# A change to a kernel

A Trainium2 kernel in Tile for eight cores. Each change is traced through the code before it is run; then its result is given, and at the end why.

## The inputs

From the reference program:

~~~python
D_MODEL = 1024
BATCH = 1
SEQ = 256
DEPTH = 2
N_ATTN = (DEPTH + 1) // 2
N_LRU = DEPTH // 2
N_DENSE = (DEPTH + 1) // 2
N_MOE = DEPTH // 2
N_HEADS = 8
HEAD_DIM = D_MODEL // N_HEADS // 2
V_DIM = 2 * HEAD_DIM
Q_BLOCK = 128
SCALE = HEAD_DIM ** -0.5
NEG_INF = -1e30
NUM_BUCKETS = 32
MAX_EXACT = NUM_BUCKETS // 2
MAX_DISTANCE = 128
D_RNN = 1280
N_LRU_BLOCKS = 10
LRU_BLOCK = D_RNN // N_LRU_BLOCKS
CONV_WIDTH = 4
LRU_C = 8.0
D_FF = 2816
N_EXPERTS = 8
TOP_K = 2
D_FF_EXPERT = 3584
NORM_EPS = 1e-6
SUBLN_EPS = 1e-5
kernel_name = "hybrid_diffattn_rglru_moe"
~~~

The reference program's inputs, by name, type and shape, before any split over the cores:

~~~text
x: bfloat16 [1, 256, 1024]
norm_mix: bfloat16 [2, 1024]
norm_ffn: bfloat16 [2, 1024]
norm_final: bfloat16 [1024]
rel_bias: bfloat16 [32, 8]
attn_w_qkv: bfloat16 [1, 1024, 3072]
attn_w_o: bfloat16 [1, 1024, 1024]
attn_lambda_q1: bfloat16 [1, 64]
attn_lambda_k1: bfloat16 [1, 64]
attn_lambda_q2: bfloat16 [1, 64]
attn_lambda_k2: bfloat16 [1, 64]
attn_subln: bfloat16 [1, 128]
lru_w_in: bfloat16 [1, 1024, 2560]
lru_conv_w: bfloat16 [1, 4, 1280]
lru_conv_b: bfloat16 [1, 1280]
lru_gate_a_w: bfloat16 [1, 10, 128, 128]
lru_gate_a_b: bfloat16 [1, 1280]
lru_gate_x_w: bfloat16 [1, 10, 128, 128]
lru_gate_x_b: bfloat16 [1, 1280]
lru_lambda: bfloat16 [1, 1280]
lru_w_out: bfloat16 [1, 1280, 1024]
ffn_w_gate: bfloat16 [1, 1024, 2816]
ffn_w_up: bfloat16 [1, 1024, 2816]
ffn_w_down: bfloat16 [1, 2816, 1024]
moe_router: bfloat16 [1, 1024, 8]
moe_w_gate: bfloat16 [1, 8, 1024, 3584]
moe_w_up: bfloat16 [1, 8, 1024, 3584]
moe_w_down: bfloat16 [1, 8, 3584, 1024]
~~~

## The kernel

This version passes the check below. Parts that the changes do not touch are left out, as marked.

~~~python
import math
import ml_dtypes
import numpy as np
import concourse.bass as bass
from concourse import mybir
f32 = mybir.dt.float32
f16 = mybir.dt.float16
bf = mybir.dt.bfloat16
i32 = mybir.dt.int32
u32 = mybir.dt.uint32
AF = mybir.ActivationFunctionType
ALU = mybir.AluOpType
AX = mybir.AxisListType
ET = mybir.EngineType
ALL = [list(range(8))]
DEPTH = 3
W8 = ("core_a", "core_b", "hbm")
PAIR = ("core_a", "core_b")
AG = "R p f -> S p R f"
def input_shard_spec():
    return {
        "rel_bias": (None, W8),
# ... lines 23 to 34 left out
def _bucket_onehot():
    m = np.arange(384)
    n = 255 - m
    nn = np.maximum(n, 0)
    nf = np.maximum(nn, 1).astype(np.float32)
    large = 16 + (np.log(nf / np.float32(16)) / np.float32(math.log(8.0)) * np.float32(16)).astype(np.int32)
    large = np.minimum(large, 31)
    b = np.where(n < 0, 32, np.where(nn < 16, nn, large))
    oh = np.zeros((33, 384), ml_dtypes.bfloat16)
    oh[b, m] = 1.0
    return oh
def _gather(tc, pairs):
    with tc.collective(replica_groups=ALL, shared_outs=[e for e, _ in pairs], sems=len(pairs)) as cc:
        sems = cc.sems
        incs = [cc.remote_dma_broadcast_einops(e, m, remote_sem=s, repeat=AG) for (e, m), s in zip(pairs, sems)]
        for (e, _), s, i in zip(pairs, sems, incs):
            cc.wait_inc(s, i, acquire=[e])
def _alltoall(tc, pairs):
    with tc.collective(replica_groups=ALL, shared_outs=[e for e, _ in pairs], sems=len(pairs)) as cc:
        sems = cc.sems
        incs = [cc.remote_dma_broadcast_einops(e, m, remote_sem=s, rearrange="R p S f -> S p R f") for (e, m), s in zip(pairs, sems)]
        for (e, _), s, i in zip(pairs, sems, incs):
            cc.wait_inc(s, i, acquire=[e])
def kernel(tc, ins, outs, tap=None):
    with tc.manual_schedule(engines={ET.PE, ET.Activation, ET.DVE, ET.SP, ET.Pool}):
        _body(tc, ins, outs, tap)
def _body(tc, ins, outs, tap):
    nc = tc.nc
    S, V, A, T, G = nc.sync, nc.vector, nc.scalar, nc.tensor, nc.gpsimd
    out = outs[0]
    def stt(o, i0, sc, i1, op0, op1, **k):
        return V.scalar_tensor_tensor(out=o, in0=i0, scalar=sc, in1=i1, op0=op0, op1=op1, **k)
    def dump(pool, ap, n):
        ob = pool.tile([128, n], bf, name="ob")
        V.tensor_copy(ob[:], ap)
        S.dma_start(out=out[0:128, 0:n], in_=ob[:])
    NT = [4 if l % 2 == 0 else 3 for l in range(8)]
    wgm, wum, wdm = {}, {}, {}
    DEP = mybir.DependencyInfo(mybir.DependencyClass.Sync, mybir.DependencyReason.DATA)
    issued = []
    def bulk(o, i, gate=None):
        d = S.dma_start(out=o, in_=i)
        if gate is not None:
            tc.add_manual_dep(d.ins, gate.ins.name, DEP, reason="behind an exchange")
        if len(issued) >= DEPTH:
            tc.add_manual_dep(d.ins, issued[-DEPTH].ins.name, DEP, reason="shallow queue")
        issued.append(d)
    pending = []
    def pump(n, gate=None):
        for j in range(min(n, len(pending))):
            bulk(*pending.pop(0), gate=gate if j < DEPTH else None)
    def load_expert(pool, l):
# ... lines 87 to 90 left out
        wgm[l] = pool.tile([128, 8, n], bf, name="wgm%d" % l, tag="wgm%d" % g)
        wum[l] = pool.tile([128, 8, n], bf, name="wum%d" % l, tag="wum%d" % g)
        wdm[l] = pool.tile([128, NT[l], 1024], bf, name="wdm%d" % l, tag="wdm%d" % g)
# ... lines 94 to 101 left out
    with tc.sbuf_pool(name="keep", bufs=1) as keep, tc.psum_pool(name="jp", bufs=1) as jp:
        wz = keep.tile([128, 512], bf, name="wz")
        V.memset(wz[:], 0.0)
        jk = jp.tile([128, 512], f32, name="jk")
        def warm(n):
            for _ in range(n):
                T.matmul(jk[:], lhsT=wz[:, 0:128], rhs=wz[:], start=True, stop=True)
        NEARLY = 5
        with tc.sbuf_pool(name="pre", bufs=1) as pre:
            idf = keep.tile([128, 128], f32, name="idf")
            G.memset(idf[:], 1.0)
            G.affine_select(out=idf[:], in_=idf[:], pattern=[[-1, 128]], compare_op=ALU.is_equal, fill=0.0, base=0, channel_multiplier=1)
            rbv = pre.tile([33, 1], bf, name="rbv")
            V.memset(rbv[32:33, :], -1e30)
            onef = keep.tile([128, 128], f32, name="onef")
            V.memset(onef[:], 1.0)
            oneb = keep.tile([128, 128], bf, name="oneb")
            V.memset(oneb[:], 1.0)
            n05 = keep.tile([128, 2], f32, name="n05")
            V.memset(n05[:], -0.5)
            idb = keep.tile([128, 128], bf, name="idb")
            V.tensor_copy(idb[:], idf[:])
            idh = keep.tile([128, 128], f16, name="idh")
            V.tensor_copy(idh[:], idf[:])
            io = keep.tile([128, 512], f16, name="io")
            G.iota(io[:], pattern=[[1, 512]], base=0, channel_multiplier=0, allow_small_or_imprecise_dtypes=True)
            iof = keep.tile([128, 8], f32, name="iof")
            G.iota(iof[:], pattern=[[1, 8]], base=0, channel_multiplier=0, allow_small_or_imprecise_dtypes=True)
            tri = keep.tile([128, 128], bf, name="tri")
# ... lines 131 to 133 left out
            oh = pre.tile([33, 384], bf, name="oh")
            x_sb = keep.tile([128, 2, 1024], bf, name="x_sb", tag="x3all")
            rows0 = pre.tile([8, 128], bf, name="rows0")
# ... lines 137 to 147 left out
            wqkv = pre.tile([128, 8, 3, 128], bf, name="wqkv")
# ... lines 149 to 151 left out
            rows = pre.tile([20, 128], bf, name="rows")
            xo = pre.tile([128, 2, 128], bf, name="xo")
            lam4 = pre.tile([1, 4, 64], bf, name="lam4")
# ... lines 155 to 159 left out
            cols0 = pre.tile([128, 8], f32, name="cols0")
            cols = keep.tile([128, 20], f32, name="cols")
            x1T = pre.tile([128, 256], f32, name="x1T")
            x2T = pre.tile([128, 256], f32, name="x2T")
            oT_all = pre.tile([128, 8, 256], f16, name="oT_all", tag="xa")
            xall_f = pre.tile([128, 8, 256], f16, name="xall_f", tag="xb")
            sall_f = pre.tile([128, 8, 2], f32, name="sall_f")
            sall_l = pre.tile([128, 8, 2], f32, name="sall_l")
            dgc = pre.tile([128, 2, 4, 128], f16, name="dgc")
            xpad = pre.tile([128, 2, 260], f16, name="xpad")
            norm_at = {}
            def finish_norm(pool, sall, tag):
                s2 = pool.tile([128, 2], f32, name="s2_" + tag)
                norm_at[tag] = V.tensor_reduce(out=s2[:], in_=sall.rearrange("p r h -> p h r"), axis=AX.X, op=ALU.add)
                V.tensor_scalar(out=s2[:], in0=s2[:], scalar1=1.0 / 1024, scalar2=1e-6, op0=ALU.mult, op1=ALU.add)
                r = pool.tile([128, 2], f32, name="r_" + tag)
                G.tensor_tensor(out=r[:], in0=s2[:], in1=n05[:], op=ALU.pow)
                return r
            def spread(pool, ps, r, tag):
                d = pool.tile([128, 2, 128], f32, name="d_" + tag)
                for h in range(2):
                    V.tensor_scalar_mul(d[:, h, :], idf[:], r[:, h:h + 1])
                for h in range(2):
                    T.matmul(ps[:, h * 128:(h + 1) * 128], lhsT=onef[:], rhs=d[:, h, :], start=True, stop=True)
            tl = keep.tile([128, 2], f32, name="tl")
            def preload(func):
                A.activation(tl[:, 0:1], onef[:, 0:1], func)
            def sumsq(pool, ps, xT, tag):
                sq = pool.tile([128, 256], bf, name="sq_" + tag)
                A.activation(sq[:], xT, AF.Square)
                for h in range(2):
                    T.matmul(ps[:, h:h + 1], lhsT=sq[:, h * 128:h * 128 + 128], rhs=oneb[:, 0:1], start=True, stop=True)
                st = pool.tile([128, 2], f32, name="st_" + tag)
                norm_at["st_" + tag] = V.tensor_copy(st[:], ps[:, 0:2])
                return st
            with tc.psum_pool(name="ps0", bufs=1) as ps0, tc.sbuf_pool(name="at", bufs=1) as at:
                warm(5)
                gp = ps0.tile([1, 384], f32, name="gp", tag="m")
                T.matmul(gp[:], lhsT=rbv[:], rhs=oh[:], start=True, stop=True)
                gb = at.tile([1, 384], bf, name="gb")
                V.tensor_copy(gb[:], gp[:])
                bias = at.tile([128, 384], bf, name="bias")
# ... lines 202 to 205 left out
                par_t = keep.tile([128, 1], f32, name="par_t")
                par = par_t[:]
                wo = pre.tile([128, 8, 128], bf, name="wo")
                bulk(wo[:], ins["attn_w_o"][0].rearrange("(k p) f -> p k f", p=128))
                wgu = [keep.tile([128, 8, 384], bf, name="wgu%d" % j, tag=("wgm5", "wum5")[j]) for j in range(2)]
# ... lines 211 to 213 left out
                wd = keep.tile([128, 3, 1024], bf, name="wd", tag="wdm5")
                bulk(wd[:, 0:2, :], ins["ffn_w_down"][0, 0:256, :].rearrange("(t p) f -> p t f", p=128))
                bulk(wd[0:96, 2, :], ins["ffn_w_down"][0, 256:352, :])
                win = pre.tile([128, 8, 4, 128], bf, name="win")
# ... lines 218 to 220 left out
                gxw = pre.tile([128, 2, 2, 128], bf, name="gxw")
                bulk(gxw[:, :, 0, :], ins["lru_gate_a_w"][0, bass.ds(blk0, 2)].rearrange("b p f -> p b f"))
                bulk(gxw[:, :, 1, :], ins["lru_gate_x_w"][0, bass.ds(blk0, 2)].rearrange("b p f -> p b f"))
                wout = pre.tile([128, 10, 128], bf, name="wout")
                bulk(wout[:], ins["lru_w_out"][0].rearrange("(k p) f -> p k f", p=128))
                gf1 = keep.tile([128, 128], bf, name="gf1")
                S.dma_start(out=gf1[:], in_=ins["norm_ffn"][1:2, :].to_broadcast([128, 128]))
                gfo = keep.tile([128, 128], bf, name="gfo")
                S.dma_start(out=gfo[:], in_=ins["norm_final"][:].unsqueeze(0).to_broadcast([128, 128]))
                S.dma_start(out=par, in_=pti[bass.ds(par_s, 1), :].to_broadcast([128, 1]))
                rt = pre.tile([128, 8], bf, name="rt")
# ... lines 232 to 234 left out
                ss = at.tile([128, 2], f32, name="ss")
                junk = at.tile([128, 2, 1024], bf, name="junk")
                pc = ps0.tile([128, 8], bf, name="pc", tag="m")
# ... lines 238 to 241 left out
                xT_ps = [ps0.tile([128, 4, 256], bf, name="xT_ps%d" % i) for i in range(2)]
                xgT = at.tile([128, 8, 256], f16, name="xgT")
# ... lines 244 to 247 left out
                t0 = at.tile([128, 2], f32, name="t0")
                V.tensor_scalar(out=t0[:], in0=ss[:], scalar1=1.0 / 1024, scalar2=1e-6, op0=ALU.mult, op1=ALU.add)
                r0 = at.tile([128, 2], f32, name="r0")
# ... lines 251 to 261 left out
                q_ps = [ps0.tile([128, 256], f32, name="q_ps%d" % t) for t in range(2)]
                qT = at.tile([128, 2, 256], f16, name="qT")
                for k in range(8):
                    T.matmul(q_ps[0][:], lhsT=wqkv[:, k, 0, :], rhs=xgT[:, k, :], start=k == 0, stop=k == 7)
                rB = ps0.tile([128, 256], f32, name="rB", tag="xT_ps0")
                spread(at, rB, r0, "a")
                lp = at.tile([1, 2, 64], f32, name="lp")
                V.tensor_tensor(out=lp[:], in0=lam4[:, 0::2, :], in1=lam4[:, 1::2, :], op=ALU.mult)
                ls = at.tile([1, 2], f32, name="ls")
                V.tensor_reduce(out=ls[:], in_=lp[:], axis=AX.X, op=ALU.add)
                le = at.tile([1, 2], f32, name="le")
                A.activation(le[:], ls[:], AF.Exp)
                rBs = at.tile([128, 256], f32, name="rBs")
# ... lines 275 to 279 left out
                v_ps = ps0.tile([128, 2, 128], f32, name="v_ps", tag="xT_ps1")
                v = at.tile([128, 2, 128], f16, name="v")
                for k in range(8):
                    T.matmul(v_ps[:, 0, :], lhsT=xgT[:, k, 0:128], rhs=wqkv[:, k, 2, :], start=k == 0, stop=k == 7)
                RNG = [(0, 128), (128, 384)]
                sc = ps0.tile([128, 2, 512], f32, name="sc")
# ... lines 286 to 292 left out
                nl = at.tile([1, 1], f32, name="nl")
                stt(nl[:], le[:, 1:2], -0.2, le[:, 0:1], ALU.add, ALU.subtract)
                nl_ps = ps0.tile([128, 1], f32, name="nl_ps", tag="m")
                T.matmul(nl_ps[:], lhsT=onef[0:1, :], rhs=nl[:], start=True, stop=True)
                nlb = at.tile([128, 1], f32, name="nlb")
                for k in range(8):
                    T.matmul(v_ps[:, 1, :], lhsT=xgT[:, k, 128:256], rhs=wqkv[:, k, 2, :], start=k == 0, stop=k == 7)
                mx = [at.tile([128, 2], f32, name="mx%d" % i) for i in range(2)]
                sm = [at.tile([128, 2], f32, name="sm%d" % i) for i in range(2)]
                p_sb = [at.tile([128, 2, hi - lo], f16, name="p_sb%d" % lo) for lo, hi in RNG]
                oT = at.tile([128, 256], f16, name="oT")
# ... lines 304 to 311 left out
                pc1 = ps0.tile([128, 20], bf, name="pc1", tag="m")
# ... lines 313 to 315 left out
                BL = [[0], [0, 1]]
                a_sb = [at.tile([128, 128 * (1 + q)], f16, name="a_sb%d" % q) for q in range(2)]
                aT = [at.tile([128, 1 + q, 128], f16, name="aT%d" % q) for q in range(2)]
                on = [at.tile([128, 128], f16, name="on%d" % q) for q in range(2)]
                oj = [at.tile([128, 128], f32, name="oj%d" % q) for q in range(2)]
                tmp = [{nm: at.tile([128, 1], f32, name="t_%s%d" % (nm, q)) for nm in ("rs", "cf", "e0", "so", "to", "ro")} for q in range(2)]
                warm(2)
                def mix(q):
                    s0, t_ = sm[q][:, 0:1], tmp[q]
                    V.reciprocal(t_["rs"][:], sm[q][:, 1:2])
                    stt(t_["cf"][:], s0, nlb[:], t_["rs"][:], ALU.mult, ALU.mult)
                    stt(a_sb[q][:], p_sb[q][:, 1, :], t_["cf"][:], p_sb[q][:, 0, :], ALU.mult, ALU.add)
                    stt(t_["e0"][:], s0, 1e-5 / 0.64, s0, ALU.mult, ALU.mult)
                    for b_ in BL[q]:
                        T.transpose(aT_ps[q][:, b_, :], a_sb[q][:, b_ * 128:b_ * 128 + 128], idh[:])
                def weigh(q):
                    V.tensor_copy(aT[q][:], aT_ps[q][:])
                    for b_ in BL[q]:
                        T.matmul(o_ps[q][:], lhsT=aT[q][:, b_, :], rhs=v[:, b_, :], start=b_ == 0, stop=b_ == q)
                    A.activation(oj[q][:], o_ps[q][:], AF.Square, accum_out=tmp[q]["so"][:])
                def root(q):
                    stt(tmp[q]["to"][:], tmp[q]["so"][:], 1.0 / 128 / 0.64, tmp[q]["e0"][:], ALU.mult, ALU.add)
                    G.tensor_tensor(out=tmp[q]["ro"][:], in0=tmp[q]["to"][:], in1=n05[:, 0:1], op=ALU.pow)
                def scaled(q):
                    V.tensor_scalar_mul(on[q][:], o_ps[q][:], tmp[q]["ro"][:])
                    T.transpose(oT_ps[q][:], on[q][:], idh[:])
                def put(q):
                    return V.tensor_scalar_mul(oT[:, q * 128:q * 128 + 128], oT_ps[q][:], cols[:, 3:4])
                V.tensor_copy(cols[:], pc1[:])
                aT_ps = [ps0.tile([128, 1 + q, 128], f16, name="aT_ps%d" % q, tag=("q_ps0", "m")[q]) for q in range(2)]
                o_ps = [ps0.tile([128, 128], f32, name="o_ps%d" % q, tag=("q_ps1", "xT_ps1")[q]) for q in range(2)]
                mix(0)
                weigh(0)
                oT_ps = [ps0.tile([128, 128], f16, name="oT_ps%d" % q, tag=("xT_ps0", "q_ps0")[q]) for q in range(2)]
# ... lines 350 to 361 left out
                xo_ps = ps0.tile([128, 256], bf, name="xo_ps", tag="m")
# ... lines 363 to 365 left out
                xoT = at.tile([128, 256], f32, name="xoT")
                V.tensor_copy(xoT[:], xo_ps[:])
                xoTg = at.tile([128, 256], f32, name="xoTg")
                V.tensor_scalar_mul(xoTg[:], xoT[:], cols[:, 1:2])
                spl = pre.tile([128, 2], f32, name="spl")
                t2 = pre.tile([128, 2], f32, name="t2")
# ... lines 372 to 379 left out
                hb = pre.tile([128, 4], f32, name="hb")
                V.tensor_scalar_mul(hb[:], cols[:, 4:8], 0.5)
                rtg = pre.tile([128, 16], f32, name="rtg")
                x1_ps = ps0.tile([128, 256], f32, name="x1_ps", tag="xT_ps0")
                for k in range(8):
                    T.matmul(x1_ps[:], lhsT=wo[:, k, :], rhs=oT_all[:, k, :], start=k == 0, stop=k == 7)
                xg1 = pre.tile([128, 256], f16, name="xg1")
# ... lines 387 to 390 left out
                sp_ps = ps0.tile([128, 2], f32, name="sp_ps", tag="m")
# ... lines 392 to 397 left out
                sp4 = pre.tile([128, 2], f32, name="sp4")
                nsp4 = pre.tile([128, 2], f32, name="nsp4")
                V.tensor_scalar_mul(sp4[:], spl[:], 4.0)
                V.tensor_scalar_mul(nsp4[:], spl[:], -4.0)
                x1Tg = pre.tile([128, 256], f32, name="x1Tg")
                V.tensor_scalar_mul(x1Tg[:], x1T[:], cols[:, 0:1])
            with tc.psum_pool(name="ps1", bufs=1, reuse_waits="tile") as ps1, tc.sbuf_pool(name="ff", bufs=1, reuse_waits="tile") as ff:
                rf = ps1.tile([128, 256], f32, name="rf")
                rfs = ff.tile([128, 256], f32, name="rfs")
                dn = [ps1.tile([128, 2, 256], f32, name="dn%d" % i) for i in range(4)]
                aT_f = ff.tile([128, 3, 256], f16, name="aT_f")
                dT = ff.tile([128, 8, 256], f16, name="dT")
                HW = [128, 128, 96]
                gu_f = {}
                def up_f(t):
                    gu_f[t] = ps1.tile([128, 2, 256], f32, name="gu_f%d" % t, tag="gu_f%d" % (t % 2))
                    w = HW[t]
                    for j in range(2):
                        for k in range(8):
                            T.matmul(gu_f[t][0:w, j, :], lhsT=wgu[j][:, k, t * 128:t * 128 + w], rhs=xall_f[:, k, :], start=k == 0, stop=k == 7)
                def act_f(t):
                    w = HW[t]
                    tg, tu, sg = [ff.tile([128, 256], f32, name="%s%d" % (nm, t)) for nm in ("tg", "tu", "sgf")]
                    V.tensor_tensor(out=tg[0:w], in0=gu_f[t][0:w, 0, :], in1=rfs[0:w], op=ALU.mult)
                    A.activation(sg[0:w], tg[0:w], AF.Silu)
                    V.tensor_tensor(out=tu[0:w], in0=gu_f[t][0:w, 1, :], in1=rfs[0:w], op=ALU.mult)
                    V.tensor_tensor(out=aT_f[0:w, t, :], in0=tu[0:w], in1=sg[0:w], op=ALU.mult)
                def down_f(t):
                    w = HW[t]
                    for k in range(8):
                        T.matmul(dn[k // 2][:, k % 2, :], lhsT=wd[0:w, t, k * 128:k * 128 + 128], rhs=aT_f[0:w, t, :], start=t == 0 and k % 2 == 0, stop=t == 2 and k % 2 == 1)
# ... lines 429 to 441 left out
                for i in range(4):
                    dT_at = (A.copy if i % 2 else V.tensor_copy)(dT[:, 2 * i:2 * i + 2, :], dn[i][:])
                dall = pre.tile([128, 8, 256], f16, name="dall", tag="xc")
                _alltoall(tc, [(dall[:], dT[:])])
                pump(1, dT_at)
# ... lines 447 to 450 left out
                x2_ps = ps1.tile([128, 256], f32, name="x2_ps", tag="gu_f0")
                for k in range(8):
                    T.matmul(x2_ps[:], lhsT=idh[:], rhs=dall[:, k, :], start=k == 0, stop=k == 7)
                xg2 = pre.tile([128, 256], f16, name="xg2")
# ... lines 455 to 458 left out
                sp2_ps = ps1.tile([128, 2], f32, name="sp2_ps", tag="gu_f1")
                st2 = sumsq(pre, sp2_ps, x2T[:], "l")
                pump(8, norm_at["st_l"])
                preload(AF.Exp)
                xall_l = pre.tile([128, 8, 256], f16, name="xall_l", tag="xa")
                _gather(tc, [(xall_l[:], xg2[:]), (sall_l[:], st2[:])])
                x2o_ps = ps1.tile([128, 2, 128], f32, name="x2o_ps", tag="rf")
                for h in range(2):
                    T.transpose(x2o_ps[:, h, :], x2T[:, h * 128:h * 128 + 128], idf[:])
                x2o = keep.tile([128, 2, 128], f32, name="x2o")
                V.tensor_copy(x2o[:], x2o_ps[:])
                warm(9)
            with tc.psum_pool(name="ps2", bufs=1, reuse_waits="tile") as ps2, tc.sbuf_pool(name="lr", bufs=1, reuse_waits="tile") as lr:
                def t22(nm, dt=f32):
                    return lr.tile([128, 2, 256], dt, name=nm)
                y, xc = t22("y", f16), t22("xc", f16)
                ta, ti, av, a2, tz, hs, gg, g2 = [t22(n) for n in ("ta", "ti", "av", "a2", "tz", "hs", "gg", "g2")]
                yall = [pre.tile([128, 8, 256], f16, name="yall%d" % b, tag=("xb", "xc")[b]) for b in range(2)]
                rb = ps2.tile([128, 256], f32, name="rb")
                rbs = lr.tile([128, 256], f32, name="rbs")
                xb_ps = [ps2.tile([128, 256], f32, name="xb_ps%d" % i) for i in range(2)]
                gt_ps = [ps2.tile([128, 256], f32, name="gt_ps%d" % i) for i in range(2)]
                cv_ps = [ps2.tile([128, 256], f32, name="cv_ps%d" % i) for i in range(2)]
                r2 = finish_norm(lr, sall_l[:], "l")
                load_expert(keep, 5)
                def proj(ps, j, ks):
                    for k in ks:
                        T.matmul(ps[:], lhsT=win[:, k, j, :], rhs=xall_l[:, k, :], start=k == 0, stop=k == 7)
                def pad(b_):
                    V.tensor_tensor(out=xpad[:, b_, 3:259], in0=xb_ps[b_][:], in1=rbs[:], op=ALU.mult)
                def conv(b_):
                    for j in range(4):
                        T.matmul(cv_ps[b_][:], lhsT=dgc[:, b_, j, :], rhs=xpad[:, b_, j:j + 256], start=j == 0, stop=j == 3)
                    A.activation(xc[:, b_, :], cv_ps[b_][:], AF.Identity, bias=cols[:, 10 + b_:11 + b_])
                gx_ps = [[None, None], [None, None]]
                def gates(b_):
                    for j in range(2):
                        gx_ps[b_][j] = ps2.tile([128, 256], f32, name="gx%d%d" % (b_, j), tag="%s_ps%d" % (("xb", "cv")[j], b_))
                        T.matmul(gx_ps[b_][j][:], lhsT=gxw[:, b_, j, :], rhs=xc[:, b_, :], start=True, stop=True)
# ... lines 498 to 506 left out
                gates(0)
                proj(gt_ps[0], 0, range(2))
                conv(1)
# ... lines 510 to 513 left out
                for b_ in range(2):
                    A.activation(ta[:, b_, :], gx_ps[b_][0][:], AF.Tanh, scale=0.5, bias=hb[:, b_:b_ + 1])
                    A.activation(av[:, b_, :], ta[:, b_, :], AF.Exp, scale=nsp4[:, b_:b_ + 1], bias=nsp4[:, b_:b_ + 1])
                    A.activation(tz[:, b_, :], ta[:, b_, :], AF.Tanh, scale=sp4[:, b_:b_ + 1], bias=sp4[:, b_:b_ + 1])
                    A.activation(ti[:, b_, :], gx_ps[b_][1][:], AF.Tanh, scale=0.5, bias=hb[:, 2 + b_:3 + b_])
                def a_part(b_):
                    V.tensor_tensor(out=a2[:, b_, :], in0=av[:, b_, :], in1=av[:, b_, :], op=ALU.mult)
                    stt(tz[:, b_, :], a2[:, b_, :], 1.0, tz[:, b_, :], ALU.add, ALU.mult)
                def g_part(b_):
                    V.tensor_tensor(out=gg[:, b_, :], in0=gt_ps[b_][:], in1=rbs[:], op=ALU.mult)
                    V.tensor_tensor(out=g2[:, b_, :], in0=gg[:, b_, :], in1=gg[:, b_, :], op=ALU.mult)
                    stt(g2[:, b_, :], g2[:, b_, :], 1.0 / 0.044715, gg[:, b_, :], ALU.add, ALU.mult)
                    A.activation(g2[:, b_, :], g2[:, b_, :], AF.Tanh, scale=0.044715 * math.sqrt(2.0 / math.pi))
# ... lines 527 to 546 left out
                x3T_ps = ps2.tile([128, 256], f32, name="x3T_ps", tag="xb_ps0")
                x3_ps = ps2.tile([128, 2, 128], f32, name="x3_ps", tag="cv_ps0")
# ... lines 549 to 555 left out
                x3T = lr.tile([128, 256], f32, name="x3T")
                V.tensor_tensor(out=x3T[:], in0=x3T_ps[:], in1=x2T[:], op=ALU.add)
                sq3 = lr.tile([128, 256], bf, name="sq3")
                A.activation(sq3[:], x3T[:], AF.Square)
                preload(AF.Silu)
                lg_ps = ps2.tile([128, 2, 17], f32, name="lg_ps", tag="xb_ps1")
# ... lines 562 to 565 left out
                st3 = lr.tile([128, 34], f32, name="st3")
                V.tensor_copy(st3[:], lg_ps[:].rearrange("p a f -> p (a f)"))
                x3o = keep.tile([128, 2, 128], f32, name="x3o")
# ... lines 569 to 571 left out
                x3g = keep.tile([128, 256], f16, name="x3g")
                x3g_at = V.tensor_tensor(out=x3g[:].rearrange("p (a f) -> p a f", a=2), in0=x3o[:], in1=gf1[:].unsqueeze(1).to_broadcast([128, 2, 128]), op=ALU.mult)
                x3all = keep.tile([128, 8, 256], f16, name="x3all", tag="x3all")
                st3all = keep.tile([128, 8, 34], f32, name="st3all")
                _gather(tc, [(st3all[:], st3[:]), (x3all[:], x3g[:])])
                warm(8)
        with tc.sbuf_pool(name="mo", bufs=1, reuse_waits="tile") as mo, tc.psum_pool(name="ps3", bufs=1, reuse_waits="tile") as ps3:
            sgs = [mo.tile([128, 256], bf, name="sg%d" % i) for i in range(2)]
            ybs = [mo.tile([128, 8, 256], f16, name="yb%d" % i) for i in range(2)]
            gus = [ps3.tile([128, 2, 256], f32, name="gu%d" % i) for i in range(3)]
# ... lines 582 to 587 left out
            lg = mo.tile([128, 2, 8], f32, name="lg")
            V.tensor_reduce(out=lg[:], in_=sv[:, :, bass.ds(par_s * 8, 8), :], axis=AX.X, op=ALU.add)
            rr = mo.tile([128, 2], f32, name="rr")
# ... lines 591 to 595 left out
            m8 = mo.tile([128, 2, 8], f32, name="m8")
            i8 = mo.tile([128, 2, 8], u32, name="i8")
            oh2 = mo.tile([128, 2, 2, 8], f32, name="oh2")
            M = mo.tile([128, 2, 8], bf, name="M")
# ... lines 600 to 603 left out
            i8f = mo.tile([128, 2, 2], f32, name="i8f")
# ... lines 605 to 608 left out
            pos_ps = ps3.tile([128, 3, 8], f32, name="pos_ps", tag="dp0")
# ... lines 610 to 615 left out
            rM = mo.tile([128, 2, 8], f32, name="rM")
            V.tensor_tensor(out=rM[:], in0=M[:], in1=rr[:].unsqueeze(2).to_broadcast([128, 2, 8]), op=ALU.mult)
            pos = mo.tile([128, 3, 8], f32, name="pos")
            V.tensor_copy(pos[:], pos_ps[:])
            cnt = pos[:, 2, :]
            regi = mo.tile([1, 16], i32, name="regi")
            V.tensor_scalar_max(regi[:, 0:8], cnt[0:1], 1.0)
            P = [mo.tile([128, 2, 256], bf, name="P%d" % l, tag="P%d" % (l % 2)) for l in range(8)]
            def build_p(l):
                for h in range(2):
                    V.tensor_scalar(out=P[l][:, h, :], in0=io[:, 0:256], scalar1=pos[:, h, l:l + 1], scalar2=rM[:, h, l:l + 1], op0=ALU.is_equal, op1=ALU.mult)
                    yield
            for _ in build_p(0):
                pass
            pairc = mo.tile([128, 4], f32, name="pairc")
            base = mo.tile([128, 4], f32, name="base")
# ... lines 632 to 635 left out
            off = mo.tile([128, 2, 8], f32, name="off")
# ... lines 637 to 640 left out
            V.tensor_copy(regi[:, 8:16], off[0:1, 0, :])
            for _ in build_p(1):
                pass
            Y = mo.tile([128, 8, 768], f16, name="Y")
            xg = [mo.tile([128, 8, 256], bf, name="xgm%d" % l, tag="xgm%d" % (l % 2)) for l in range(8)]
            ac = [mo.tile([128, 4, 256], bf, name="ac%d" % l, tag="ac%d" % (l % 2)) for l in range(8)]
            sT = [T.shape_register(i) for i in range(3)]
            sA = [A.shape_register(i) for i in range(6)]
            def load(eng, i, lo, hi):
                return nc.s_assert_within(eng.value_load(regi[0:1, i:i + 1]), lo, hi, skip_runtime_bounds_check_because="counts of 256 tokens, at least 1, and their sums below 512")
            def set_n(l):
                n = load(T, l, 1, 256)
                T.move_shape([sT[l % 3]], [[(1, n)]])
                n = load(A, l, 1, 256)
                A.move_shape([sA[l % 3]], [[(1, n)]])
                A.move_shape([sA[3 + l % 3]], [[(1, n), (256, 2)]])
            def gather(l, kp):
                s = sT[l % 3]
                gp = ps3.tile([128, 2, 256], f32, name="gp%d_%d" % (l, kp), tag="ga%d" % (kp % 2))
                for j in range(2):
                    k = 2 * kp + j
                    for h in range(2):
                        T.matmul(gp[:, j, :].shape_from_register(s), lhsT=x3all[:, k, h * 128:h * 128 + 128],
                                 rhs=P[l][:, h, :].shape_from_register(s), start=h == 0, stop=h == 1)
                sa = sA[3 + l % 3]
                A.activation(xg[l][:, 2 * kp:2 * kp + 2, :].shape_from_register(sa), gp[:].shape_from_register(sa), AF.Copy)
            ctr = [0]
            def up(l, t):
                s = sT[l % 3]
                gu = gus[ctr[0] % 3]
                sg_ = sgs[ctr[0] % 2]
                ctr[0] += 1
                for j, w in enumerate((wgm[l], wum[l])):
                    for k in range(8):
                        T.matmul(gu[:, j, :].shape_from_register(s), lhsT=w[:, k, t * 128:t * 128 + 128],
                                 rhs=xg[l][:, k, :].shape_from_register(s), start=k == 0, stop=k == 7)
                A.activation(sg_[:].shape_from_register(sA[l % 3]), gu[:, 0, :].shape_from_register(sA[l % 3]), AF.Silu)
                V.tensor_tensor(out=ac[l][:, t, :], in0=sg_[:], in1=gu[:, 1, :], op=ALU.mult)
            def down(l, kps):
                s = sT[l % 3]
                yb = ybs[l % 2]
                for kp in kps:
                    dp = ps3.tile([128, 2, 256], f32, name="dp%d_%d" % (l, kp), tag="dp%d" % (kp % 2))
                    for j in range(2):
                        k = 2 * kp + j
                        for t in range(NT[l]):
                            T.matmul(dp[:, j, :].shape_from_register(s), lhsT=wdm[l][:, t, k * 128:k * 128 + 128],
                                     rhs=ac[l][:, t, :].shape_from_register(s), start=t == 0, stop=t == NT[l] - 1)
                    sa = sA[3 + l % 3]
                    A.activation(yb[:, 2 * kp:2 * kp + 2, :].shape_from_register(sa), dp[:].shape_from_register(sa), AF.Copy)
                if 3 not in kps:
                    return
                if l < 6:
                    G.tensor_copy(Y[:, :, bass.ds(load(G, 8 + l, 0, 512), 256)], yb[:])
                else:
                    V.tensor_copy(Y[:, :, bass.ds(vo6[0], 256)], yb[:])
            vo6, vo7 = [], []
            def down_last():
                l, s = 7, sT[7 % 3]
                for kp in range(4):
                    dp = gus[(ctr[0] + kp) % 3]
                    for j in range(2):
                        k = 2 * kp + j
                        for t in range(NT[l]):
                            T.matmul(dp[:, j, :].shape_from_register(s), lhsT=wdm[l][:, t, k * 128:k * 128 + 128],
                                     rhs=ac[l][:, t, :].shape_from_register(s), start=t == 0, stop=t == NT[l] - 1)
                    if kp % 2:
                        A.activation(Y[:, 2 * kp:2 * kp + 2, bass.ds(vo7[1], 256)], dp[:], AF.Copy)
                    else:
                        V.tensor_copy(Y[:, 2 * kp:2 * kp + 2, bass.ds(vo7[0], 256)], dp[:])
            gt = mo.tile([128, 2, 2], f32, name="gt")
            sl = mo.tile([128, 2, 2, 2], f32, name="sl")
            def slots():
                dv = mo.tile([128, 2], f32, name="dv")
                V.tensor_tensor(out=dv[:], in0=m8[:, :, 0], in1=m8[:, :, 1], op=ALU.subtract)
                yield
                V.tensor_tensor(out=dv[:], in0=dv[:], in1=rr[:], op=ALU.mult)
                yield
                A.activation(dv[:], dv[:], AF.Tanh, scale=0.5)
                yield
                V.tensor_scalar(out=gt[:, :, 0], in0=dv[:], scalar1=0.5, scalar2=0.5, op0=ALU.mult, op1=ALU.add)
                yield
                V.tensor_scalar(out=gt[:, :, 1], in0=dv[:], scalar1=-0.5, scalar2=0.5, op0=ALU.mult, op1=ALU.add)
                yield
                slo = mo.tile([128, 2, 2, 2], f32, name="slo")
                for o in range(2):
                    slot = mo.tile([128, 2, 8], f32, name="slot%d" % o)
                    ohs = mo.tile([128, 2, 2, 8], f32, name="ohs%d" % o)
                    V.tensor_tensor(out=slot[:], in0=pos[:, 0:2, :], in1=off[:, o, :].unsqueeze(1).to_broadcast([128, 2, 8]), op=ALU.add)
                    yield
                    V.tensor_tensor(out=ohs[:], in0=oh2[:], in1=slot[:].unsqueeze(2).to_broadcast([128, 2, 2, 8]), op=ALU.mult)
                    yield
                    V.tensor_reduce(out=slo[:, o], in_=ohs[:], axis=AX.X, op=ALU.add)
                    yield
                sd = mo.tile([128, 2, 2], f32, name="sd")
                V.tensor_tensor(out=sd[:], in0=slo[:, 1], in1=slo[:, 0], op=ALU.subtract)
                yield
                stt(sl[:, 0], sd[:], par, slo[:, 0], ALU.mult, ALU.add)
                yield
                stt(sd[:], sd[:], par, slo[:, 1], ALU.mult, ALU.subtract)
                yield
                V.tensor_scalar_mul(sl[:, 1], sd[:], -1.0)
                yield
            Gma = keep.tile([128, 2, 4, 256], f16, name="Gma")
            pgas = [keep.tile([128, 2, 512], f16, name="pga%d" % o, tag=("wum1", "wdm1")[o]) for o in range(2)]
            def combine_matrix(o):
                pga = pgas[o]
                for h in range(2):
                    pg2 = mo.tile([128, 512], f16, name="pg2%d%d" % (o, h), tag="pg2")
                    V.tensor_scalar(out=pga[:, h, :], in0=io[:], scalar1=sl[:, o, h, 0:1], scalar2=gt[:, h, 0:1], op0=ALU.is_equal, op1=ALU.mult)
                    yield
                    V.tensor_scalar(out=pg2[:], in0=io[:], scalar1=sl[:, o, h, 1:2], scalar2=gt[:, h, 1:2], op0=ALU.is_equal, op1=ALU.mult)
                    yield
                    V.tensor_tensor(out=pga[:, h, :], in0=pga[:, h, :], in1=pg2[:], op=ALU.add)
                    yield
            def combine_transposed(o):
                pga = pgas[o]
                Gp = ps3.tile([128, 4, 256], f16, name="Gp%d" % o, tag="dp%d" % o)
                for q in range(4):
                    for h in range(2):
                        T.transpose(Gp[:, q, h * 128:h * 128 + 128], pga[:, h, q * 128:q * 128 + 128], idh[:])
                for q in range(4):
                    (A.copy if q % 2 else V.tensor_copy)(Gma[:, o, q], Gp[:, q])
            def all_background():
                yield from build_p(2)
                yield from build_p(3)
                for i, _ in enumerate(slots()):
                    if i % 3 == 2:
                        yield
                yield from build_p(4)
                yield from build_p(5)
                yield from build_p(6)
                yield from build_p(7)
                for o in range(2):
                    yield from combine_matrix(o)
            background = all_background()
            def step(n):
                for _ in range(n):
                    next(background, None)
            set_n(0)
            for kp in range(4):
                gather(0, kp)
            for l in range(8):
                up(l, 0)
                step(1)
                if l < 7:
                    set_n(l + 1)
                    gather(l + 1, 0)
                if l == 7:
                    vo6.append(load(V, 14, 0, 512))
                    vo7.append(load(V, 15, 0, 512))
                    vo7.append(load(A, 15, 0, 512))
                if l:
                    down(l - 1, [0] if l < 7 else [0, 1])
                up(l, 1)
                step(1)
                if l:
                    down(l - 1, [1, 2] if l < 7 else [2, 3])
                if l < 7:
                    gather(l + 1, 1)
                up(l, 2)
                step(1)
                if 0 < l < 7:
                    down(l - 1, [3])
                if l < 7:
                    gather(l + 1, 2)
                if NT[l] == 4:
                    up(l, 3)
                    step(1)
                if l < 7:
                    gather(l + 1, 3)
            down_last()
            yr = [keep.tile([128, 8, 256], f16, name="yr%d" % i, tag=("wgm2", "wum2")[i]) for i in range(2)]
            _alltoall(tc, [(yr[i][:], Y[:, :, i * 256:i * 256 + 256]) for i in range(2)])
            step(99)
            combine_transposed(0)
            combine_transposed(1)
            warm(4)
            Yt = keep.tile([128, 2, 4, 128], f16, name="Yt", tag="wgm3")
            for i in range(2):
                for o in range(2):
                    yp = ps3.tile([128, 2, 128], f32, name="yp%d%d" % (i, o), tag=("ga0", "ga1", "dp0", "dp1")[2 * i + o])
                    for q in range(2):
                        for k in range(4):
                            T.matmul(yp[:, q, :], lhsT=yr[i][:, 2 * k + o, q * 128:q * 128 + 128], rhs=idh[:], start=k == 0, stop=k == 3)
                    (A.copy if o else V.tensor_copy)(Yt[:, o, 2 * i:2 * i + 2, :], yp[:])
            x4o = mo.tile([128, 2, 128], f32, name="x4o")
            pay = mo.tile([128, 2, 128], bf, name="pay")
            payf = mo.tile([128, 2], f32, name="payf")
            sj = mo.tile([128, 2, 128], f32, name="sj")
            for h in range(2):
                xp = ps3.tile([128, 128], f32, name="xp%d" % h, tag="gu%d" % h)
                for n_, (q, o) in enumerate([(q, o) for q in range(4) for o in range(2)]):
                    T.matmul(xp[:], lhsT=Gma[:, o, q, h * 128:h * 128 + 128], rhs=Yt[:, o, q, :], start=n_ == 0, stop=n_ == 7)
                V.tensor_tensor(out=x4o[:, h, :], in0=xp[:], in1=x3o[:, h, :], op=ALU.add)
                V.tensor_tensor(out=pay[:, h, :], in0=x4o[:, h, :], in1=gfo[:], op=ALU.mult)
                A.activation(sj[:, h, :], x4o[:, h, :], AF.Square, accum_out=payf[:, h:h + 1])
            if tap == "x4":
                return dump(mo, x4o[:].rearrange("p a f -> p (a f)"), 256)
            pfall = mo.tile([128, 8, 2], f32, name="pfall")
            pall = keep.tile([128, 8, 256], bf, name="pall", tag="wdm2")
            _gather(tc, [(pfall[:], payf[:]), (pall[:], pay[:].rearrange("p a f -> p (a f)"))])
            pv = pall[:].rearrange("p r (a f) -> p a r f", a=2)
            fs = mo.tile([128, 2], f32, name="fs")
            V.tensor_reduce(out=fs[:], in_=pfall[:].rearrange("p r a -> p a r"), axis=AX.X, op=ALU.add)
            V.tensor_scalar(out=fs[:], in0=fs[:], scalar1=1.0 / 1024, scalar2=1e-6, op0=ALU.mult, op1=ALU.add)
            fr = mo.tile([128, 2], f32, name="fr")
            G.tensor_tensor(out=fr[:], in0=fs[:], in1=n05[:], op=ALU.pow)
            ob = keep.tile([128, 2, 1024], bf, name="ob", tag="wgm1")
# ... lines 850 to 853 left out
~~~

## The check

Each version is built for the chip and then run in the instruction-level simulator with its race detector on. The run must end, and the outputs must be finite and agree with the reference within bounds. A version can fail by a data race, a semaphore race, a deadlock, NaN or inf, wrong values, a read of memory that it has not written, or a refusal by the build. The simulator fills memory that was never written with NaN and refuses most reads of bytes that still belong to an earlier tile. Tile gives a tile its slot at its first write; tiles of one tag take their slots in the order in which the code first writes them, while other ready work may be reordered; a deadlock over slots is found when the kernel is built. The race detector takes semaphore waits and drains, with what follows from them, as order. Queue order serves between TensorE's matmuls and transposes, except in the row-tile case below; on another engine it does not order a compute instruction's write after an earlier compute instruction's read, whatever the distance. It also counts as data races, when nothing orders them, two engines on one PSUM bank and 32-partition quadrant, reads included; two matmuls from different row tiles of one tiling mode into one bank and quadrant; and two Pool instructions in which different Q7 cores both read or both write the same 16 partitions, the cores being counted from each operand's start partition. A wait on an engine's compute instruction covers its earlier compute instructions. Most reads of SBUF or PSUM bytes last written under another tensor's name are refused, padding included.

## Change 1, to the kernel above

~~~diff
--- before.py
+++ after.py
@@ -443,7 +443,7 @@
                     dT_at = (A.copy if i % 2 else V.tensor_copy)(dT[:, 2 * i:2 * i + 2, :], dn[i][:])
                 dall = pre.tile([128, 8, 256], f16, name="dall", tag="xc")
                 _alltoall(tc, [(dall[:], dT[:])])
-                pump(1, dT_at)
+                pump(2, dT_at)
                 warm(13)
                 V.tensor_scalar_mul(rtg[:, 0:8], rt[:], cols[:, 2:3])
                 for j in range(2):
@@ -458,7 +458,7 @@
                     return dump(ff, x2T[:], 256)
                 sp2_ps = ps1.tile([128, 2], f32, name="sp2_ps", tag="gu_f1")
                 st2 = sumsq(pre, sp2_ps, x2T[:], "l")
-                pump(8, norm_at["st_l"])
+                pump(10, norm_at["st_l"])
                 preload(AF.Exp)
                 xall_l = pre.tile([128, 8, 256], f16, name="xall_l", tag="xa")
                 _gather(tc, [(xall_l[:], xg2[:]), (sall_l[:], st2[:])])
@@ -644,19 +644,20 @@
             Y = mo.tile([128, 8, 768], f16, name="Y")
             xg = [mo.tile([128, 8, 256], bf, name="xgm%d" % l, tag="xgm%d" % (l % 2)) for l in range(8)]
             ac = [mo.tile([128, 4, 256], bf, name="ac%d" % l, tag="ac%d" % (l % 2)) for l in range(8)]
-            sT = [T.shape_register(i) for i in range(3)]
+            sT = [T.shape_register(i) for i in range(4)]
             sA = [A.shape_register(i) for i in range(6)]
             def load(eng, i, lo, hi):
                 return nc.s_assert_within(eng.value_load(regi[0:1, i:i + 1]), lo, hi, skip_runtime_bounds_check_because="counts of 256 tokens, at least 1, and their sums below 512")
-            def set_n(l):
+            def set_t(l):
                 n = load(T, l, 1, 256)
-                T.move_shape([sT[l % 3]], [[(1, n)]])
+                T.move_shape([sT[l % 4]], [[(1, n)]])
+            def set_a(l):
                 n = load(A, l, 1, 256)
                 A.move_shape([sA[l % 3]], [[(1, n)]])
                 A.move_shape([sA[3 + l % 3]], [[(1, n), (256, 2)]])
             def gather(l, kp):
-                s = sT[l % 3]
-                gp = ps3.tile([128, 2, 256], f32, name="gp%d_%d" % (l, kp), tag="ga%d" % (kp % 2))
+                s = sT[l % 4]
+                gp = ps3.tile([128, 2, 256], f32, name="gp%d_%d" % (l, kp), tag=("ga0", "ga1", "dp0", "dp1")[kp if l == 0 else kp % 2])
                 for j in range(2):
                     k = 2 * kp + j
                     for h in range(2):
@@ -666,7 +667,7 @@
                 A.activation(xg[l][:, 2 * kp:2 * kp + 2, :].shape_from_register(sa), gp[:].shape_from_register(sa), AF.Copy)
             ctr = [0]
             def up(l, t):
-                s = sT[l % 3]
+                s = sT[l % 4]
                 gu = gus[ctr[0] % 3]
                 sg_ = sgs[ctr[0] % 2]
                 ctr[0] += 1
@@ -677,7 +678,7 @@
                 A.activation(sg_[:].shape_from_register(sA[l % 3]), gu[:, 0, :].shape_from_register(sA[l % 3]), AF.Silu)
                 V.tensor_tensor(out=ac[l][:, t, :], in0=sg_[:], in1=gu[:, 1, :], op=ALU.mult)
             def down(l, kps):
-                s = sT[l % 3]
+                s = sT[l % 4]
                 yb = ybs[l % 2]
                 for kp in kps:
                     dp = ps3.tile([128, 2, 256], f32, name="dp%d_%d" % (l, kp), tag="dp%d" % (kp % 2))
@@ -696,7 +697,7 @@
                     V.tensor_copy(Y[:, :, bass.ds(vo6[0], 256)], yb[:])
             vo6, vo7 = [], []
             def down_last():
-                l, s = 7, sT[7 % 3]
+                l, s = 7, sT[7 % 4]
                 for kp in range(4):
                     dp = gus[(ctr[0] + kp) % 3]
                     for j in range(2):
@@ -765,7 +766,7 @@
                 yield from build_p(2)
                 yield from build_p(3)
                 for i, _ in enumerate(slots()):
-                    if i % 3 == 2:
+                    if i < 3 or i % 3 == 2:
                         yield
                 yield from build_p(4)
                 yield from build_p(5)
@@ -777,38 +778,45 @@
             def step(n):
                 for _ in range(n):
                     next(background, None)
-            set_n(0)
+            set_t(0)
+            set_a(0)
             for kp in range(4):
                 gather(0, kp)
+            set_t(1)
+            set_t(2)
+            set_a(1)
             for l in range(8):
+                more = l < 7
                 up(l, 0)
                 step(1)
-                if l < 7:
-                    set_n(l + 1)
+                if more:
                     gather(l + 1, 0)
                 if l == 7:
                     vo6.append(load(V, 14, 0, 512))
                     vo7.append(load(V, 15, 0, 512))
                     vo7.append(load(A, 15, 0, 512))
                 if l:
-                    down(l - 1, [0] if l < 7 else [0, 1])
+                    down(l - 1, [0] if more else [0, 1])
                 up(l, 1)
                 step(1)
                 if l:
-                    down(l - 1, [1, 2] if l < 7 else [2, 3])
-                if l < 7:
+                    down(l - 1, [1, 2] if more else [2, 3])
+                if more:
                     gather(l + 1, 1)
-                up(l, 2)
+                if NT[l] == 4:
+                    up(l, 2)
+                    step(1)
+                if more:
+                    gather(l + 1, 2)
+                    if l:
+                        down(l - 1, [3])
+                    gather(l + 1, 3)
+                if l < 5:
+                    set_t(l + 3)
+                up(l, NT[l] - 1)
                 step(1)
-                if 0 < l < 7:
-                    down(l - 1, [3])
-                if l < 7:
-                    gather(l + 1, 2)
-                if NT[l] == 4:
-                    up(l, 3)
-                    step(1)
-                if l < 7:
-                    gather(l + 1, 3)
+                if l < 6:
+                    set_a(l + 2)
             down_last()
             yr = [keep.tile([128, 8, 256], f16, name="yr%d" % i, tag=("wgm2", "wum2")[i]) for i in range(2)]
             _alltoall(tc, [(yr[i][:], Y[:, :, i * 256:i * 256 + 256]) for i in range(2)])
@@ -817,6 +825,11 @@
             combine_transposed(1)
             warm(4)
             Yt = keep.tile([128, 2, 4, 128], f16, name="Yt", tag="wgm3")
+            x4o = mo.tile([128, 2, 128], f32, name="x4o")
+            pay = mo.tile([128, 2, 128], bf, name="pay")
+            payf = mo.tile([128, 2], f32, name="payf")
+            sj = mo.tile([128, 2, 128], f32, name="sj")
+            xp = [ps3.tile([128, 128], f32, name="xp%d" % h, tag="gu%d" % h) for h in range(2)]
             for i in range(2):
                 for o in range(2):
                     yp = ps3.tile([128, 2, 128], f32, name="yp%d%d" % (i, o), tag=("ga0", "ga1", "dp0", "dp1")[2 * i + o])
@@ -824,15 +837,13 @@
                         for k in range(4):
                             T.matmul(yp[:, q, :], lhsT=yr[i][:, 2 * k + o, q * 128:q * 128 + 128], rhs=idh[:], start=k == 0, stop=k == 3)
                     (A.copy if o else V.tensor_copy)(Yt[:, o, 2 * i:2 * i + 2, :], yp[:])
-            x4o = mo.tile([128, 2, 128], f32, name="x4o")
-            pay = mo.tile([128, 2, 128], bf, name="pay")
-            payf = mo.tile([128, 2], f32, name="payf")
-            sj = mo.tile([128, 2, 128], f32, name="sj")
+                for h in range(2):
+                    for o in range(2):
+                        for q in (2 * i, 2 * i + 1):
+                            T.matmul(xp[h][:], lhsT=Gma[:, o, q, h * 128:h * 128 + 128], rhs=Yt[:, o, q, :], start=o + q == 0, stop=o == 1 and q == 3)
             for h in range(2):
-                xp = ps3.tile([128, 128], f32, name="xp%d" % h, tag="gu%d" % h)
-                for n_, (q, o) in enumerate([(q, o) for q in range(4) for o in range(2)]):
-                    T.matmul(xp[:], lhsT=Gma[:, o, q, h * 128:h * 128 + 128], rhs=Yt[:, o, q, :], start=n_ == 0, stop=n_ == 7)
-                V.tensor_tensor(out=x4o[:, h, :], in0=xp[:], in1=x3o[:, h, :], op=ALU.add)
+                V.tensor_tensor(out=x4o[:, h, :], in0=xp[h][:], in1=x3o[:, h, :], op=ALU.add)
+            for h in range(2):
                 V.tensor_tensor(out=pay[:, h, :], in0=x4o[:, h, :], in1=gfo[:], op=ALU.mult)
                 A.activation(sj[:, h, :], x4o[:, h, :], AF.Square, accum_out=payf[:, h:h + 1])
             if tap == "x4":
~~~

### Trace

1. The diff, hunk by hunk.
 - `pump(1, dT_at)` becomes `pump(2, dT_at)`: queued weight loads on the SP queue.
 - `pump(8, norm_at["st_l"])` becomes `pump(10, ...)`: the same queue.
 - `sT` grows to four shape registers; `set_n` splits into `set_t` (mod 4, TensorE) and `set_a` (mod 3, ScalarE); `gather(0, kp)` takes tags ga0, ga1, dp0, dp1.
 - `up`, `down` and `down_last` index `sT[l % 4]`.
 - `all_background` yields at `i < 3 or i % 3 == 2` inside `slots()`.
 - The main loop is reordered: register loads move earlier, `gather(l + 1, 2..3)` and `down(l - 1, [3])` come before the last `up`.
 - `x4o`, `pay`, `payf`, `sj` and the `xp` pair are declared earlier.
 - The `xp` matmuls accumulate per `i`, and the tail loop is split over `h`.

2. Pumps. `pump` takes `min(n, len(pending))`, so an empty list is safe, and `gate` covers the first three issued while `issued[-DEPTH]` chains the rest. Which tiles the extra loads fill is in `load_expert` and other lines left out; nothing printed shows a conflict, and no more is claimed.

3. TensorE shape registers. Is one overwritten while still needed? `set_t(0)`, then `set_t(1)` and `set_t(2)` fill 0, 1, 2. Trip l=0 sets register 3. Trip l=1 sets `4 % 4 = 0`, last used by l=0; `down(0, [0])`, `down(0, [1, 2])` and `down(0, [3])` all stand earlier in that trip. Trip l=4 sets register 3 for l=7 after `down(3, [3])`. `gather(l + 1, ...)` finds its register set at least one trip before. `down_last` uses `7 % 4 = 3`, which nothing sets again. The counts come out right in the TensorE stream.

4. ScalarE shape registers. Trip l needs l-1, l and l+1. `set_a(l + 2)` at the end of the trip rewrites `(l - 1) % 3`, after the copies of `down(l - 1)` and after the `Silu` of the last `up`. For l=0 it fills register pair 2 for the first time; for l=5 it loads 7 over 4. At l=6 and l=7 nothing is loaded. All six values in use are the right ones at each trip. `regi[:, 0:8]` is written before `set_t(0)`, so the earlier loads have their data.

5. PSUM tags of `gather(0, kp)`. `pos_ps` has dp0 and is copied into `pos` before; gp0_2 takes dp0 and gp0_3 takes dp1. The next tiles of those tags are dp0_0 and dp0_1, first written in trip l=1, after the copies into `xg[0]` that `up(0, 0)` already needs. The next ga0 is gp1_0. No cycle appears.

6. Background generator, counted by hand. `slots()` yields 5 times before the loop over `o` (i 0 to 4), 3 for each `o` (i 5 to 10), and 4 after it (i 11 to 14): 15 in all. The old filter passed i = 2, 5, 8, 11, 14, which is 5 yields. The new one passes 0, 1, 2, 5, 8, 11, 14, which is 7. Each `next` therefore does the following:
 - 1, 2: `P[2]` h=0, h=1.
 - 3, 4: `P[3]` h=0, h=1.
 - 5 to 11: `slots()`.
 - 12, 13: `P[4]` h=0, h=1.
 - 14, 15: `P[5]`; 16, 17: `P[6]`; 18, 19: `P[7]`; 20 on: the combine matrices.

7. Steps spent before each gather. `NT` is 4, 3, 4, 3, and so on, and each trip steps once per `up`: trip l=0 ends at 4, l=1 at 7, l=2 at 11, l=3 at 14, l=4 at 18, l=5 at 21. `gather(l + 1, 0)` follows the first step of trip l.
 - `gather(2, 0)`: after 5, needs 2.
 - `gather(3, 0)`: after 8, needs 4.
 - `gather(4, 0)`: after 12, needs 13.
 - `gather(5, 0)`: after 15, needs 15.
 - `gather(6, 0)`: after 19, needs 17.
 - `gather(7, 0)`: after 22, needs 19.
 One entry is short. Under the old filter `P[4]` was complete at step 11, one before its reader.

8. The short entry, followed. In trip l=3, `up(3, 0)` and step 12 write only `P[4][:, 0, :]`. Then `gather(4, 0)` runs `T.matmul(..., rhs=P[4][:, h, :].shape_from_register(s), start=h == 0, stop=h == 1)` for both halves. The h=1 half is written by step 13, which follows `up(3, 1)`, later in the code. Does any dependency put that write first? Tile tracks accesses in the order they are traced, so the later write becomes a write after a read, not a producer. Can the bytes be valid some other way? `P[4]` has tag "P0", the slot that `P[2]` held; its h=1 half was last written under `P[2]`'s name. With n at least 1 (`tensor_scalar_max(..., 1.0)`), the matmul reads at least one column there. The check refuses such a read, and no schedule avoids it.

9. The rest of the loop. `gather(4, 1)` comes after step 13 and would be whole. `ac`, `yb` and `gus` keep the order of their uses: `down(l - 1, [3])` still precedes `up(l + 1, 0)`, and `up(l, 2)` moved behind it for NT=3 still precedes `down(l, ...)` of the next trip. `step(99)` finishes all 31 yields before `combine_transposed`.

10. Tail. `xp[0]` and `xp[1]` sit in tags gu0 and gu1, one bank each. For each h, the order is (q,o) = (0,0) with start, (1,0), (0,1), (1,1), then (2,0), (3,0), (2,1), (3,1) with stop. `o + q == 0` holds once and `o == 1 and q == 3` once. The yp groups of i=1 open in dp0 and dp1 while `xp` is still open; the PSUM page of the Trainium skill limits a `first_mm` clear to its own bank, so the partial sums survive. The `Yt` quarters read at i=0 are those written at i=0. `x4o`, `pay` and `payf` are written before being read. This part holds.

11. Weighing. The registers, tags and tail hold up on the printed lines. The added yields delay `P[4]` by two steps, and `gather(4, 0)` then reads a half that still belongs to `P[2]`. That is certain on every schedule and is met in trip l=3, before the tail. The forecast is a refused read of another tile's bytes.

Verdict before the run: it reads memory that it has not written, or goes out of bounds (chance of passing: 3 in 100).

### Result

The version read memory that it had not written, or went out of bounds.

~~~text
concourse.bass_interp.WorkerFailure: Worker process crashed during simulation: 1 (exit code 1), 2 (exit code 1), 3 (exit code 1), 4 (exit code 1), 5 (exit code 1), 6 (exit code 1), 7 (exit code 1), 8 (exit code 1)
Worker 1 raised RuntimeError: Attempt to read data for sbuf tensor P4_1035 (id: 187) accessed memory that's potentially conflicting with
- P2_1033 (line 623, id: 185)
(The other workers' errors are in this exception's `raised`, and on stderr.)
~~~

## Trying a fix

Step 8 found this fault: in trip l=3, `gather(4, 0)` reads `P[4][:, 1, :]` one step before it is written. P4_1035 is that tile, and P2_1033 is the earlier tile of tag P0. One yield fewer in `slots()` completes `P[4]` at step 12 and keeps part of the finer spreading.

~~~diff
--- before.py
+++ after.py
@@ -767,5 +767,5 @@
                 yield from build_p(3)
                 for i, _ in enumerate(slots()):
-                    if i < 3 or i % 3 == 2:
+                    if i == 1 or i % 3 == 2:
                         yield
                 yield from build_p(4)
~~~

The filter now passes i = 1, 2, 5, 8, 11, 14, six yields. P[4] takes steps 11 and 12, P[5] 13 and 14, P[6] 15 and 16, P[7] 17 and 18; their gathers start after 12, 15, 19 and 22. P[7] at step 17 must wait for gather(5, 3), which needs no later Vector result, so no deadlock is expected. A hidden fault in the moved loads, the registers or the tail remains possible. Chance of passing: 84 in 100.

The patched version passed the check.

The pass confirms the yield count: `P[4]` is whole at step 12 and `gather(4, 0)` follows it. The patch cures the fault and gives up one of the two added yields; the rest of the change stays. No step of margin is left at that reader; building `P[4]` before `slots()` might be another place to mend. The patched version was not run on a chip.

## Why change 1 failed

The rule is that a producing write must be traced before its reader, since Tile turns a later write into one that waits for the read; it comes from how Tile tracks accesses. Before the change the five yields of `slots()` put the last half of `P[4]` at step 11, against a reader after step 12.

A chip would be harmed: the late write is ordered after the read, so the matmuls of `gather(4, 0)` take `P[2]`'s selection for the second half of the tokens.

The trace in hindsight. The forecast was right, and by the true cause. Steps 6 to 8 decided it, and their counts hold. Step 3 has one false detail: "finds its register set at least one trip before". `set_t(1)` stands just before the loop and `gather(1, 0)` is in trip 0, so no whole trip lies between; the register is still set in time. Step 2 rested on left-out lines. The first run stopped at the read of P4 and left the registers, the reordered loop and the tail open; the patched version keeps them as the change wrote them and passed, so steps 3, 4, 5 and 10 are borne out in their conclusions. It also shows no fault from the pumps of step 2.

To carry over. When a change alters how many yields a background generator spends before a later build, or moves the steps or the readers, recount for each reader the step at which its last piece is written against the steps taken before that reader.
